# A change to a kernel

A Trainium2 kernel in Tile for eight cores. Each change is traced through the code before it is run; then its result is given, and at the end why.

## The inputs

From the reference program:

~~~python
D_MODEL = 1024
BATCH = 1
SEQ = 256
DEPTH = 1
DEC_BATCH = 1
DEC_SEQ = 2048
PAST_LEN = 128
CONV_WIDTH = D_MODEL // 2
CONV_GROUPS = 8
CONV_TAPS = 3
N_HEADS = 8
QK_NOPE_DIM = 64
QK_ROPE_DIM = 32
V_HEAD_DIM = 64
ATTN_WIDTH = N_HEADS * V_HEAD_DIM
Q_LORA_RANK = 384
KV_LORA_RANK = 256
MIX_WIDTH = CONV_WIDTH + ATTN_WIDTH
ROPE_THETA = 10000.0
Q_BLOCK = 128
NORM_EPS = 1e-6
SPLIT_SIZES = (CONV_WIDTH, CONV_WIDTH, CONV_WIDTH, CONV_WIDTH,
               Q_LORA_RANK, KV_LORA_RANK, QK_ROPE_DIM, ATTN_WIDTH)
IN_WIDTH = 4 * CONV_WIDTH + Q_LORA_RANK + KV_LORA_RANK + QK_ROPE_DIM + ATTN_WIDTH
kernel_name = "hymba_shortconv_mla_sandwich_encoder"
_drawn_inputs = setup_float32
def setup_float32(seed: int = 0) -> dict:
    key = jax.random.key(0)
    ks = jax.random.split(key, 12)
    f32 = jnp.float32
    nrm = lambda k, shp, scale: (jax.random.normal(k, shp, f32) * scale)
    return {
        "x_prompt": nrm(ks[0], (BATCH, SEQ, D_MODEL), 1.0),
        "x_sample": nrm(ks[1], (DEC_BATCH, DEC_SEQ, D_MODEL), 1.0),
        "norm_pre": 1.0 + nrm(ks[2], (DEPTH, D_MODEL), 0.02),
        "w_in": nrm(ks[3], (DEPTH, D_MODEL, IN_WIDTH), D_MODEL ** -0.5),
        "conv_w": nrm(ks[4], (DEPTH, CONV_TAPS, CONV_WIDTH), CONV_TAPS ** -0.5),
        "q_norm": 1.0 + nrm(ks[5], (DEPTH, Q_LORA_RANK), 0.02),
        "w_uq": nrm(ks[6], (DEPTH, Q_LORA_RANK, N_HEADS * (QK_NOPE_DIM + QK_ROPE_DIM)), Q_LORA_RANK ** -0.5),
        "kv_norm": 1.0 + nrm(ks[7], (DEPTH, KV_LORA_RANK), 0.02),
        "w_ukv": nrm(ks[8], (DEPTH, KV_LORA_RANK, N_HEADS * (QK_NOPE_DIM + V_HEAD_DIM)), KV_LORA_RANK ** -0.5),
        "w_out": nrm(ks[9], (DEPTH, MIX_WIDTH, D_MODEL), MIX_WIDTH ** -0.5),
        "norm_post": 1.0 + nrm(ks[10], (DEPTH, D_MODEL), 0.02),
    }
def setup_float32(seed=0):
    import zlib
    import numpy as np
    out = dict(_drawn_inputs(seed))
    spreads = {}
    factors = {'q_norm': 8.0, 'kv_norm': 8.0, 'norm_post': 4.123}
    for name, (base, spread) in spreads.items():
        noise = np.random.default_rng([zlib.crc32(name.encode()), seed]).standard_normal(out[name].shape)
        drawn = base * np.exp(spread * noise) if base else spread * noise
        out[name] = __import__('jax').numpy.asarray(drawn.astype(out[name].dtype))
    for name, factor in factors.items():
        out[name] = (out[name] * factor).astype(out[name].dtype)
    return out
def setup_inputs():
    return {k: jnp.asarray(v).astype(jnp.bfloat16) for k, v in setup_float32(0).items()}
~~~

## The kernel

This version passes the check below.

~~~python
import math
import numpy as np
import concourse.bass as bass
import concourse.tile as tile
from concourse.libnrt import PhysicalAddress, get_dma_mask_from_physical, logical_to_physical_core_id
from concourse import mybir
F32 = mybir.dt.float32
F16 = mybir.dt.float16
BF = mybir.dt.bfloat16
AF = mybir.ActivationFunctionType
ALU = mybir.AluOpType
AX = mybir.AxisListType
ENG = mybir.EngineType
D = 1024
NT = 292
NK = 290
PO = 258
H = 8
EPS = 1e-6
GROUPS = [list(range(8))]
def input_shard_spec():
    return {}
def _tables():
    inv = 1.0 / (10000.0 ** (np.arange(0, 32, 2, dtype=np.float32) / 32.0))
    tab = np.ones((8, 128, 2 * NT + 1), np.float32)
    for r in range(8):
        pos = np.zeros(NT, np.float32)
        pos[1:257] = r * 256 + np.arange(256)
        pos[259:291] = r * 32 + np.arange(32)
        ang = (pos[None, :] * inv[:, None].astype(np.float32)).astype(np.float32)
        c, s = np.cos(ang), np.sin(ang)
        for j in range(4):
            tab[r, 32 * j : 32 * j + 32, 0:NT] = np.concatenate([c, c])
            tab[r, 32 * j : 32 * j + 32, NT : 2 * NT] = np.concatenate([-s, s])
        if r == 0:
            tab[r, 35, 2 * NT] = 0.0
            tab[r, 1, 2 * NT] = 0.0
        if r == 7:
            tab[r, 0, 2 * NT] = 0.0
            tab[r, 34, 2 * NT] = 0.0
    return tab
def kernel(tc: tile.TileContext, ins: dict, outs: list) -> None:
    nc = tc.nc
    tab_d = nc.inline_tensor(_tables(), name="rope_tab")
    with (
        tc.sbuf_pool(name="cst", bufs=1) as cst,
        tc.sbuf_pool(name="wk", bufs=2) as wk,
        tc.psum_pool(name="ps", bufs=1) as ps,
        tc.manual_schedule(engines={ENG.PE, ENG.Activation, ENG.DVE, ENG.Pool, ENG.SP}),
    ):
        _body(tc, nc, ins, outs, tab_d, cst, wk, ps)
def _body(tc, nc, ins, outs, tab_d, cst, wk, ps):
    xs, xp = ins["x_sample"], ins["x_prompt"]
    w_in, w_uq, w_ukv, w_out = ins["w_in"], ins["w_uq"], ins["w_ukv"], ins["w_out"]
    y_p, y_s = outs
    state = {}
    def S():
        return ps.tile([128, 2, 512], F32, name="pS", tag="S", bufs=2)
    def Tt(dt=F32, shape=None):
        return ps.tile(shape or [128, 512], dt, name="pT", tag="T", bufs=2)
    def M(j, dt=F32, shape=None):
        return ps.tile(shape or [128, 512], dt, name=f"pM{j}", tag=f"M{j}")
    x_sb = [cst.tile([128, D], BF, name=f"x{i}") for i in range(3)]
    xpo = cst.tile([32, D], BF, name="xpo")
    rows = cst.tile([25, 128], BF, name="rows")
    tab = cst.tile([128, 2 * NT + 1], F32, name="tab")
    ident = cst.tile([128, 128], F16, name="ident")
    ident_b = cst.tile([128, 128], BF, name="ident_b")
    warm = cst.tile([128, 512], BF, name="warm", tag="cv")
    ones256 = cst.tile([128, 128], BF, name="ones256")
    ones128 = cst.tile([128, 128], BF, name="ones128")
    lnc = cst.tile([128, 1], F32, name="lnc")
    def wtile(n, name):
        return cst.tile([128, 8, n], BF, name=name, tag=name)
    wkv, wql = wtile(288, "wkv"), wtile(384, "wql")
    wza, wzc, wu, wc, wb = (wtile(512, nm) for nm in ("wza", "wzc", "wu", "wc", "wb"))
    wukv = cst.tile([128, 2, 1024], BF, name="wukv", tag="wukv")
    wuq = cst.tile([128, 3, 768], BF, name="wuq", tag="wuq")
    wo = cst.tile([128, 8, D], BF, name="wo")
    gpost = cst.tile([128, D], BF, name="gpost")
    def wload(eng, t, c0, c1):
        eng.dma_start(t[:], w_in[0, :, c0:c1].rearrange("(k p) c -> p k c", p=128))
    nc.vector.memset(warm[:], 0.0)
    nc.scalar.preload_act_table_set("natural_log_exp_and_others")
    nc.gpsimd.dma_start(rows[0:8, :], ins["norm_pre"][0].rearrange("(k p) -> k p", p=128))
    nc.gpsimd.dma_start(rows[8:11, :], ins["q_norm"][0].rearrange("(k p) -> k p", p=128))
    nc.gpsimd.dma_start(rows[11:13, :], ins["kv_norm"][0].rearrange("(k p) -> k p", p=128))
    nc.gpsimd.dma_start(rows[13:25, :], ins["conv_w"][0].rearrange("t (k p) -> (t k) p", p=128))
    pid = nc.partition_id([ENG.SP])
    pid_a = nc.partition_id([ENG.Activation])
    nc.sync.dma_start(x_sb[0][:], xs[0, bass.ds(pid * 256, 128), :])
    nc.scalar.dma_start(x_sb[1][:], xs[0, bass.ds(pid_a * 256 + 128, 128), :])
    nc.sync.dma_start(x_sb[2][2:34, :], xp[0, bass.ds(pid * 32, 32), :])
    wload(nc.scalar, wkv, 2432, 2720)
    nc.sync.dma_start(x_sb[2][0:1, :], xs[0, bass.ds((pid * 256 + 256) % 2048, 1), :])
    nc.sync.dma_start(x_sb[2][35:36, :], xs[0, bass.ds((pid * 256 + 2047) % 2048, 1), :])
    nc.sync.dma_start(x_sb[2][1:2, :], xp[0, bass.ds((pid * 32 + 255) % 256, 1), :])
    nc.sync.dma_start(x_sb[2][34:35, :], xp[0, bass.ds((pid * 32 + 32) % 256, 1), :])
    nc.sync.dma_start(tab[:], tab_d[bass.ds(pid, 1), :, :].rearrange("o p t -> (o p) t"))
    nc.sync.dma_start(wukv[:], w_ukv[0].rearrange("(k p) c -> p k c", p=128))
    wload(nc.sync, wql, 2048, 2432)
    nc.sync.dma_start(wuq[:], w_uq[0].rearrange("(k p) c -> p k c", p=128))
    wload(nc.sync, wza, 2720, 3232)
    wload(nc.sync, wzc, 1536, 2048)
    nc.sync.dma_start(xpo[:], xp[0, bass.ds(pid * 32, 32), :])
    nc.gpsimd.memset(ident[:], 0.0)
    nc.gpsimd.affine_select(
        out=ident[:], in_=ident[:], compare_op=ALU.not_equal, fill=1.0, base=0, pattern=[[-1, 128]], channel_multiplier=1
    )
    nc.vector.tensor_copy(ident_b[:], ident[:])
    nc.vector.memset(ones256[:], 1.0 / 256)
    nc.vector.memset(ones128[:], 1.0 / 128)
    nc.vector.memset(lnc[:], 0.5 * math.log(3.0) - 0.5 * math.log(96.0))
    KT = cst.tile([97, H, NK], F16, name="KT")
    V = cst.tile([128, 2, H, 65], BF, name="V")
    Vp = cst.tile([32, H, 65], BF, name="Vp")
    latkv = cst.tile([128, 2, 388], F16, name="latkv")
    sqkv = cst.tile([128, 2, NT], BF, name="sqkv")
    wkp = cst.tile([128, 8, 128], BF, name="wkp", tag="wkp")
    wk_c = cst.tile([128, 2, 512], BF, name="wk_c")
    wqn = cst.tile([128, 3, 512], BF, name="wqn", tag="wqn")
    wqp = cst.tile([128, 3, 2, 256], BF, name="wqp", tag="wqp")
    nc.vector.memset(latkv[:, :, NT:388], 0.0)
    nc.gpsimd.memset(wkp[:, :, 64:128], 0.0)
    nc.gpsimd.memset(KT[96:97, :, :], 1.0)
    nc.gpsimd.memset(V[:, :, :, 64:65], 1.0)
    nc.gpsimd.memset(Vp[:, :, 64:65], 1.0)
    nc.gpsimd.tensor_copy(wkp[:, :, 0:32], wkv[:, :, 256:288])
    nc.gpsimd.tensor_copy(wkp[:, :, 32:48], wkv[:, :, 272:288])
    nc.gpsimd.tensor_copy(wkp[:, :, 48:64], wkv[:, :, 256:272])
    for k in range(2):
        nc.gpsimd.tensor_copy(
            wk_c[:, k, :].rearrange("p (h d) -> p h d", d=64),
            wukv[:, k, :].rearrange("p (h e) -> p h e", e=128)[:, :, 0:64],
        )
    for k in range(3):
        src = wuq[:, k, :].rearrange("p (h e) -> p h e", e=96)
        pe = wqp[:, k, 0, :].rearrange("p (h e) -> p h e", e=32)
        sw = wqp[:, k, 1, :].rearrange("p (h e) -> p h e", e=32)
        nc.gpsimd.tensor_copy(pe, src[:, :, 64:96])
        nc.gpsimd.tensor_copy(sw[:, :, 0:16], src[:, :, 80:96])
        nc.gpsimd.tensor_copy(sw[:, :, 16:32], src[:, :, 64:80])
    for k in range(3):
        src = wuq[:, k, :].rearrange("p (h e) -> p h e", e=96)
        nc.gpsimd.tensor_copy(wqn[:, k, :].rearrange("p (h d) -> p h d", d=64), src[:, :, 0:64])
    pw = M(1)
    def spin(n):
        for _ in range(n):
            nc.tensor.matmul(pw[:], warm[:, 0:128], warm[:], start=True, stop=True)
    hT = cst.tile([128, 8, NT], F16, name="hT", tag="hT")
    scal = cst.tile([128, 25], F32, name="scal")
    sq_junk = cst.tile([128, D], BF, name="sq_junk")
    sq_junk2 = cst.tile([128, D], BF, name="sq_junk2", tag="gz")
    ss3 = [cst.tile([128, 1], F32, name=f"ssx{i}") for i in range(3)]
    ln3 = [cst.tile([128, 1], F32, name=f"lnx{i}") for i in range(3)]
    rs3 = [cst.tile([128, 1], F32, name=f"rsx{i}") for i in range(3)]
    dg3 = [cst.tile([128, 128], F16, name=f"dg{i}", tag=f"y{i}0") for i in range(3)]
    sizes = (128, 128, 36)
    def x_rstd(i):
        n = sizes[i]
        nc.scalar.activation(ln3[i][:n, :], ss3[i][:n, :], AF.Ln, scale=1.0 / D, bias=EPS)
        nc.scalar.activation(rs3[i][:n, :], ln3[i][:n, :], AF.Exp, scale=-0.5)
    def x_sq(i):
        n = sizes[i]
        nc.scalar.activation(sq_junk[:n, :], x_sb[i][:n, :], AF.Square, accum_out=ss3[i][:n, :])
    def x_diag(i):
        n = sizes[i]
        if i == 2:
            nc.vector.tensor_mul(rs3[i][:n, :], rs3[i][:n, :], tab[:n, 2 * NT : 2 * NT + 1])
        nc.vector.tensor_scalar_mul(dg3[i][:n, :n], ident[:n, :n], rs3[i][:n, 0:1])
    def x_t(i):
        n = sizes[i]
        pt = S()[:].rearrange("p a (b t) -> p (a b) t", t=128)
        for k in range(8):
            nc.tensor.matmul(
                pt[:, k, 0:n], x_sb[i][:n, k * 128 : (k + 1) * 128], dg3[i][:n, :n], start=True, stop=True
            )
        return pt
    def g_mul(dst, src, k0, k1):
        gb = scal[:, k0:k1].unsqueeze(2)
        nc.vector.tensor_tensor(dst, src, gb.to_broadcast(list(dst.shape)), ALU.mult)
    spin(10)
    pr = M(0, BF, [128, 32])
    nc.tensor.transpose(pr[:, 0:25], rows[:, :], ident_b[0:25, 0:25])
    nc.vector.scalar_tensor_tensor(
        sq_junk2[:], x_sb[1][:], 1.0, x_sb[1][:], ALU.mult, ALU.mult, accum_out=ss3[1][:]
    )
    nc.vector.tensor_copy(scal[:], pr[:, 0:25])
    x_sq(0)
    x_rstd(0)
    x_rstd(1)
    x_diag(0)
    pt = x_t(0)
    spin(2)
    x_diag(1)
    g_mul(hT[:, :, 1:129], pt, 0, 8)
    pt = x_t(1)
    spin(3)
    x_sq(2)
    x_rstd(2)
    x_diag(2)
    g_mul(hT[:, 0:4, 129:257], pt[:, 0:4, :], 0, 4)
    for k in range(4, 8):
        nc.scalar.activation(hT[:, k, 129:257], pt[:, k, :], AF.Copy, scale=scal[:, k : k + 1])
    pt = x_t(2)
    g_mul(hT[:, :, 257:292], pt[:, :, 0:35], 0, 8)
    g_mul(hT[:, :, 0:1], pt[:, :, 35:36], 0, 8)
    def proj(out, w, c):
        for k in range(8):
            nc.tensor.matmul(out, w[:, k, c * 128 : (c + 1) * 128], hT[:, k, :], start=(k == 0), stop=(k == 7))
    def proj2(w, jj):
        p = S()
        for e in range(2):
            proj(p[:, e, 0:NT], w, 2 * jj + e)
        return p
    rk = cst.tile([128, NT], F32, name="rk")
    mq = cst.tile([128, NT], F32, name="mq")
    latq = cst.tile([128, 3, NT], F16, name="latq")
    sqq = cst.tile([128, 3, NT], BF, name="sqq")
    kr = cst.tile([32, 2, NT], F32, name="kr")
    kpe = cst.tile([32, NT], F16, name="kpe")
    pkv = S()
    for k in range(2):
        proj(pkv[:, k, 0:NT], wkv, k)
    nc.scalar.activation(sqkv[:], pkv[:, :, 0:NT], AF.Square)
    pkp = M(0)
    proj(pkp[:, 0:NT], wkp, 0)
    nc.vector.tensor_tensor(kr[:, 0, :], pkp[0:32, 0:NT], tab[0:32, 0:NT], ALU.mult)
    nc.vector.tensor_tensor(kr[:, 1, :], pkp[32:64, 0:NT], tab[32:64, NT : 2 * NT], ALU.mult)
    pss = M(1)
    for k in range(2):
        nc.tensor.matmul(pss[:, 0:NT], ones256[:], sqkv[:, k, :], start=(k == 0), stop=(k == 1))
    nc.scalar.activation(rk[:], pss[:, 0:NT], AF.Ln, bias=EPS)
    nc.scalar.activation(rk[:], rk[:], AF.Exp, scale=-0.5)
    pqs = [Tt()[:, 0:NT], Tt()[:, 0:NT]]
    for k in range(2):
        proj(pqs[k], wql, k)
        nc.scalar.activation(sqq[:, k, :], pqs[k], AF.Square)
    for k in range(2):
        nc.vector.scalar_tensor_tensor(
            latkv[:, k, 0:NT], pkv[:, k, 0:NT], scal[:, 11 + k : 12 + k], rk[:], ALU.mult, ALU.mult
        )
    nc.vector.tensor_tensor(kpe[:], kr[:, 0, :], kr[:, 1, :], ALU.add)
    nc.vector.tensor_copy(KT[64:96, :, :], kpe[:, 1 : 1 + NK].unsqueeze(1).to_broadcast([32, H, NK]))
    def k_up(jj):
        pk = S()
        for j2 in range(2):
            j = 2 * jj + j2
            for k in range(2):
                nc.tensor.matmul(
                    pk[:, j2, 0:NT], wk_c[:, k, j * 128 : (j + 1) * 128], latkv[:, k, 0:NT],
                    start=(k == 0), stop=(k == 1),
                )
        nc.vector.tensor_copy(KT[0:64, 4 * jj : 4 * jj + 3 : 2, :], pk[0:64, :, 1 : 1 + NK])
        nc.scalar.activation(KT[0:64, 4 * jj + 1 : 4 * jj + 4 : 2, :], pk[64:128, :, 1 : 1 + NK], AF.Copy)
    def v_up(j, p):
        o = (1, 129, 259)[j]
        for k in range(2):
            nc.tensor.matmul(
                p[:, :], latkv[:, k, o : o + 128],
                wukv[:, k, :].rearrange("p (h e) -> p h e", e=128)[:, :, 64:128],
                start=(k == 0), stop=(k == 1),
            )
    k_up(0)
    k_up(1)
    pqs.append(M(0)[:, 0:NT])
    proj(pqs[2], wql, 2)
    nc.scalar.activation(sqq[:, 2, :], pqs[2], AF.Square)
    pza = S()
    proj(pza[:, 0, 0:NT], wza, 0)
    pssq = M(1)
    for k in range(3):
        nc.tensor.matmul(pssq[:, 0:NT], ones128[:], sqq[:, k, :], start=(k == 0), stop=(k == 2))
    nc.scalar.activation(mq[:], pssq[:, 0:NT], AF.Ln, bias=3 * EPS)
    nc.scalar.activation(mq[:], mq[:], AF.Exp, scale=-0.5, bias=lnc[:, 0:1])
    for k in range(3):
        nc.vector.scalar_tensor_tensor(
            latq[:, k, :], pqs[k], scal[:, 8 + k : 9 + k], mq[:], ALU.mult, ALU.mult
        )
    proj(pza[:, 1, 0:NT], wza, 1)
    gz = cst.tile([128, 4, NT], BF, name="gz", tag="gz")
    gc = cst.tile([128, 4, NT], BF, name="gc")
    nc.scalar.activation(gz[:, 0:2, :], pza[:, :, 0:NT], AF.Silu)
    QT = cst.tile([97, H, NK], F16, name="QT")
    rab = cst.tile([128, 2, 2, NT], F16, name="rab", tag="rab")
    ra, rb = rab[:, 0], rab[:, 1]
    mixT = cst.tile([128, 8, NK], BF, name="mixT")
    cu = cst.tile([128, 4, NT], BF, name="cu", tag="wkp")
    cv = cst.tile([128, 4, NK], BF, name="cv", tag="cv")
    u_sb = cst.tile([128, 4, NT], BF, name="u_sb")
    def q_pe(e, dst, t0):
        p = S()
        for j in range(2):
            for k in range(3):
                nc.tensor.matmul(
                    p[:, j, 0:NT], wqp[:, k, e, j * 128 : j * 128 + 128], latq[:, k, :], start=(k == 0), stop=(k == 2)
                )
        nc.vector.tensor_tensor(
            dst, p[:, :, 0:NT], tab[:, t0 : t0 + NT].unsqueeze(1).to_broadcast([128, 2, NT]), ALU.mult
        )
    def q_nope(jj):
        p = S()
        for j2 in range(2):
            j = 2 * jj + j2
            for k in range(3):
                nc.tensor.matmul(
                    p[:, j2, 0:NT], wqn[:, k, j * 128 : j * 128 + 128], latq[:, k, :], start=(k == 0), stop=(k == 2)
                )
        nc.vector.tensor_copy(QT[0:64, 4 * jj : 4 * jj + 3 : 2, :], p[0:64, :, 1 : 1 + NK])
        nc.scalar.activation(QT[0:64, 4 * jj + 1 : 4 * jj + 4 : 2, :], p[64:128, :, 1 : 1 + NK], AF.Copy)
    def gate(w, dst, jj):
        p = proj2(w, jj)
        nc.scalar.activation(dst[:, 2 * jj : 2 * jj + 2, :], p[:, :, 0:NT], AF.Silu)
    def conv_u(j):
        p = Tt()
        proj(p[:, 0:NT], wu, j)
        nc.scalar.activation(u_sb[:, j, :], p[:, 0:NT], AF.Copy)
    def conv_c(j):
        p = S()
        proj(p[:, 0, 0:NT], wc, j)
        wt = [scal[:, 13 + 4 * t + j : 14 + 4 * t + j] for t in range(3)]
        nc.vector.tensor_tensor(cu[:, j, :], p[:, 0, 0:NT], u_sb[:, j, :], ALU.mult)
        nc.vector.tensor_scalar_mul(cv[:, j, :], cu[:, j, 0:NK], wt[0])
        nc.vector.scalar_tensor_tensor(cv[:, j, :], cu[:, j, 1 : 1 + NK], wt[1], cv[:, j, :], ALU.mult, ALU.add)
        nc.vector.scalar_tensor_tensor(cv[:, j, :], cu[:, j, 2 : 2 + NK], wt[2], cv[:, j, :], ALU.mult, ALU.add)
        nc.gpsimd.tensor_mul(cv[:, j, :], cv[:, j, :], gc[:, j, 1 : 1 + NK])
    def conv_b(j):
        p = S()
        proj(p[:, 0, 0:NT], wb, j)
        nc.vector.tensor_tensor(mixT[:, j, :], p[:, 0, 1 : 1 + NK], cv[:, j, :], ALU.mult)
    gate(wza, gz, 1)
    q_pe(0, ra, 0)
    q_pe(1, rb, NT)
    for h in range(H):
        sl = slice(32 * (h % 4), 32 * (h % 4) + 32)
        nc.vector.tensor_tensor(
            QT[64:96, h, :], ra[sl, h // 4, 1 : 1 + NK], rb[sl, h // 4, 1 : 1 + NK], ALU.add
        )
    pv01 = S()
    v_up(0, pv01[:, 0])
    v_up(1, pv01[:, 1])
    nc.scalar.activation(V[:, :, :, 0:64], pv01[:].rearrange("p b (h d) -> p b h d", d=64), AF.Copy)
    pv2 = S()
    v_up(2, pv2[:, 0])
    nc.vector.tensor_copy(Vp[:, :, 0:64], pv2[0:32, 0, :].rearrange("p (h d) -> p h d", d=64))
    KTa = cst.tile([97, 8, H, NK], F16, name="KTa")
    Va = cst.tile([128, 8, 2, H, 65], BF, name="Va")
    Vpa = cst.tile([128, 2, H, 65], BF, name="Vpa")
    with tc.collective(replica_groups=GROUPS, shared_outs=[KTa[:], Va[:], Vpa[:]], sems=2) as cc:
        n = cc.remote_dma_broadcast_einops(
            KTa[:].rearrange("p r h t -> p r (h t)"), KT[:].rearrange("p h t -> p (h t)"),
            remote_sem=cc.sems[0], repeat="R p f -> S p R f",
        )
        wload(nc.gpsimd, wu, 0, 512)
        m = cc.remote_dma_broadcast_einops(
            Va[:].rearrange("p r b h d -> p r (b h d)"), V[:].rearrange("p b h d -> p (b h d)"),
            remote_sem=cc.sems[1], repeat="R p f -> S p R f",
        )
        m += cc.remote_dma_broadcast_einops(
            Vpa[:].rearrange("p a h d -> p a (h d)"), Vp[:].rearrange("p h d -> p (h d)"),
            remote_sem=cc.sems[1], repeat="R (a p) f -> S (R p) a f", sizes={"a": 2},
        )
        wload(nc.gpsimd, wc, 1024, 1536)
        wload(nc.gpsimd, wb, 512, 1024)
        nc.gpsimd.dma_start(wo[:], w_out[0].rearrange("(k p) c -> p k c", p=128))
        nc.gpsimd.dma_start(gpost[:], ins["norm_post"][0].partition_broadcast(128))
        cc.wait_inc(cc.sems[0], n, acquire=[KTa[:]])
        cc.wait_inc(cc.sems[1], m, acquire=[Va[:], Vpa[:]])
    q_nope(0)
    gate(wzc, gc, 0)
    q_nope(1)
    units = [(b, h) for b in range(2) for h in range(H)]
    att_all = cst.tile([128, 3, 512], BF, name="att_all", tag="wukv")
    att = [att_all[:, 0], att_all[:, 1]]
    att_p = att_all[0:32, 2]
    PTa = cst.tile([128, 2, 16, 128], BF, name="PTa", tag="wza")
    PTb = cst.tile([128, 16, 128], BF, name="PTb", tag="wql")
    PTs = [PTa[:, 0], PTa[:, 1], PTb[:]]
    PT = {}
    om = [M(j) for j in range(2)]
    def s_pass(i, c):
        b, h = units[i]
        if c == 0:
            state[i] = wk.tile([128, 2], F32, name="nm2", bufs=4)
        nm2 = state[i]
        p = S()
        for e in range(2):
            r = 4 * c + 2 * e
            nc.tensor.matmul(
                p[:, e, :], QT[0:96, h, b * 128 : b * 128 + 128], KTa[0:96, r : r + 2, h, 0:256],
                start=True, stop=True,
            )
        nc.vector.tensor_reduce(
            nm2[:, c : c + 1], p[:].rearrange("p a b -> p (a b)"), AX.X, ALU.max, negate=True
        )
        if c == 1:
            nm = wk.tile([128, 1], F16, name="nm", bufs=4)
            nc.vector.tensor_tensor(nm[:], nm2[:, 0:1], nm2[:, 1:2], ALU.min)
            state[i] = nm
    def row(i):
        b, h = units[i]
        pm = om[1 - (max(i - 2, 0) // 4) % 2][:, 384:512]
        nc.tensor.matmul(pm, state[i][:, 0:1].to_broadcast([128, 128]), ident[:], start=True, stop=True)
        nc.scalar.activation(QT[96:97, h, b * 128 : b * 128 + 128], pm[96:97, :], AF.Copy)
    def st_pass(i, c):
        b, h = units[i]
        pt = PTs[i % 3]
        PT[i] = pt
        p = Tt()
        for e in range(4):
            kt = 4 * c + e
            r, hf = kt // 2, kt % 2
            nc.tensor.matmul(
                p[:, e * 128 : e * 128 + 128], KTa[0:97, r, h, hf * 128 : hf * 128 + 128],
                QT[0:97, h, b * 128 : b * 128 + 128], start=True, stop=True,
            )
        nc.scalar.activation(
            pt[:, 4 * c : 4 * c + 4, :], p[:].rearrange("p (k q) -> p k q", q=128), AF.Exp
        )
    def pv(i, half):
        b, h = units[i]
        hh = h % 4
        o, pt = om[(i // 4) % 2][:, 0:260].rearrange("p (h d) -> p h d", d=65), PT[i]
        for kt in range(8 * half, 8 * half + 8):
            nc.tensor.matmul(
                o[:, hh, :], pt[:, kt, :], Va[:, kt // 2, kt % 2, h, :], start=(kt == 0), stop=(kt == 15)
            )
        if hh == 3 and half == 1:
            rc = wk.tile([128, 4], F32, name="rc")
            nc.vector.reciprocal(rc[:], o[:, :, 64])
            nc.vector.tensor_tensor(
                att[b][:, (h - 3) * 64 : (h + 1) * 64].rearrange("p (h d) -> p h d", d=64),
                o[:, :, 0:64], rc[:].unsqueeze(2).to_broadcast([128, 4, 64]), ALU.mult,
            )
    def att_t(b, g):
        pm = ps.tile([128, 2, 128], BF, name="pA", tag="T" if (b, g) == (1, 1) else "S", bufs=2)
        for e in range(2):
            c = 2 * g + e
            nc.tensor.transpose(pm[:, e, :], att[b][:, c * 128 : (c + 1) * 128], ident_b[:])
        nc.vector.tensor_tensor(
            mixT[:, 4 + 2 * g : 6 + 2 * g, b * 128 : b * 128 + 128], pm[:],
            gz[:, 2 * g : 2 * g + 2, 1 + b * 128 : 129 + b * 128], ALU.mult,
        )
    KTp = cst.tile([97, 2, H, 128], F16, name="KTp", tag="wuq")
    for a in range(2):
        nc.gpsimd.tensor_copy(
            KTp[:, a, :, :].rearrange("p h (r t) -> p h r t", t=16),
            KTa[:, :, :, PO + a * 16 : PO + a * 16 + 16].rearrange("p r h t -> p h r t"),
        )
    pst = {}
    def p_s():
        p = S()[:, 0]
        for h in range(H):
            nc.tensor.matmul(
                p[(h % 4) * 32 : (h % 4) * 32 + 32, (h // 4) * 256 : (h // 4) * 256 + 256],
                QT[0:96, h, PO : PO + 32], KTa[0:96, :, h, PO : PO + 32],
                start=True, stop=True, tile_position=(0, (h % 4) * 32), skip_group_check=True,
            )
        nm = cst.tile([128, 2], F16, name="nmp")
        nc.vector.tensor_reduce(nm[:], p.rearrange("p (g k) -> p g k", g=2), AX.X, ALU.max, negate=True)
        pst["nm"] = nm
    def p_row():
        pm = Tt()
        for g in range(2):
            nc.tensor.matmul(
                pm[:, g * 128 : g * 128 + 128], pst["nm"][:, g : g + 1].to_broadcast([128, 128]), ident[:],
                start=True, stop=True,
            )
        nc.scalar.activation(
            QT[96:97, :, PO : PO + 32], pm[96:97, 0:256].rearrange("p (h q) -> p h q", q=32), AF.Copy
        )
    def p_st():
        p = Tt()
        for a in range(2):
            for h in range(H):
                i = a * 8 + h
                nc.tensor.matmul(
                    p[:, i * 32 : i * 32 + 32], KTp[0:97, a, h, :],
                    QT[0:97, h, PO : PO + 32], start=True, stop=True,
                )
        ptp = cst.tile([128, 16, 32], BF, name="ptp")
        nc.scalar.activation(ptp[:], p[:].rearrange("p (k q) -> p k q", q=32), AF.Exp)
        pst["pt"] = ptp
    def p_pv():
        p = S()
        for h in range(H):
            for a in range(2):
                nc.tensor.matmul(
                    p[0:32, h // 4, (h % 4) * 65 : (h % 4) * 65 + 65], pst["pt"][:, a * 8 + h, :],
                    Vpa[:, a, h, :], start=(a == 0), stop=(a == 1),
                )
        rc = cst.tile([32, 2, 4], F32, name="rcp")
        ov = p[0:32, :, 0:260].rearrange("p g (h d) -> p g h d", d=65)
        nc.vector.reciprocal(rc[:], ov[:, :, :, 64])
        for g in range(2):
            nc.vector.tensor_tensor(
                att_p[:, g * 256 : g * 256 + 256].rearrange("p (h d) -> p h d", d=64),
                ov[:, g, :, 0:64], rc[:, g, :].unsqueeze(2).to_broadcast([32, 4, 64]), ALU.mult,
            )
    def p_t():
        pm = ps.tile([128, 4, 32], BF, name="pA", tag="S", bufs=2)
        for c in range(4):
            nc.tensor.transpose(pm[:, c, :], att_p[:, c * 128 : (c + 1) * 128], ident_b[0:32, 0:32])
        nc.vector.tensor_tensor(
            mixT[:, 4:8, PO : PO + 32], pm[:], gz[:, :, PO + 1 : PO + 33], ALU.mult
        )
    Y = [[cst.tile([128, 512], BF, name=f"Y{i}{e}", tag=f"y{i}{e}") for e in range(2)] for i in range(3)]
    Ya = [
        [cst.tile([128, 8, 512], BF, name=f"Ya{i}{e}", tag=(("wu", "wc"), ("wb", "wzc"))[i][e]) for e in range(2)]
        for i in range(2)
    ]
    Ya2 = cst.tile([128, 2, D], BF, name="Ya2", tag="hT")
    po = {}
    yt = [cst.tile([128, D], BF, name=f"yt{i}", tag=("wqn", "wqp", "rab")[i]) for i in range(3)]
    def out_mm(i, e, ks):
        n, o = ((128, 0), (128, 128), (32, PO))[i]
        if i not in po:
            p = S()
            po[i] = [p[:, 0], p[:, 1]]
        for k in ks:
            nc.tensor.matmul(
                po[i][e][:n, :], mixT[:, k, o : o + n], wo[:, k, e * 512 : e * 512 + 512],
                start=(k == 0), stop=(k == 7),
            )
    def out_sq(i, e):
        n = (128, 128, 32)[i]
        if e == 0:
            state["ss", i] = wk.tile([128, 2], F32, name="ss2")
        nc.scalar.activation(
            sq_junk[:n, e * 512 : e * 512 + 512], po[i][e][:n, :], AF.Square, accum_out=state["ss", i][:n, e : e + 1]
        )
    def out_norm(i):
        n = (128, 128, 32)[i]
        ss, p = state["ss", i], po[i]
        s1 = wk.tile([128, 1], F32, name="ss")
        lnv = wk.tile([128, 1], F32, name="lnv")
        rstd = wk.tile([128, 1], F32, name="rstd")
        nc.vector.tensor_tensor(s1[:n, :], ss[:n, 0:1], ss[:n, 1:2], ALU.add)
        nc.scalar.activation(lnv[:n, :], s1[:n, :], AF.Ln, scale=1.0 / D, bias=EPS)
        nc.scalar.activation(rstd[:n, :], lnv[:n, :], AF.Exp, scale=-0.5)
        t = yt[i]
        xin = x_sb[i] if i < 2 else xpo
        for e in range(2):
            es = slice(e * 512, e * 512 + 512)
            nc.vector.scalar_tensor_tensor(t[:n, es], p[e][:n, :], rstd[:n, 0:1], gpost[:n, es], ALU.mult, ALU.mult)
            nc.vector.tensor_tensor(Y[i][e][:n, :], t[:n, es], xin[:n, es], ALU.add)
    n = len(units)
    extra = {}
    for i, f in enumerate(
        [(conv_u, 0), (conv_u, 1), (conv_c, 0), (conv_c, 1), (conv_u, 2), (conv_b, 0), (conv_c, 2), (conv_u, 3),
         (conv_b, 1), (conv_c, 3), (conv_b, 2), (conv_b, 3)]
    ):
        extra[i] = f
    def unit(i):
        late = (0, 1)[i - n + 2] if i >= n - 2 else None
        st_pass(i, 0)
        if i == n - 1:
            out_sq(0, 0)
            out_sq(0, 1)
            out_norm(0)
        if i + 2 < n:
            s_pass(i + 2, 0)
        st_pass(i, 1)
        if i + 1 < n and i % 4 != 1:
            row(i + 1)
        if i >= 1:
            pv(i - 1, 0)
        if late is not None:
            out_mm(late, 0, range(6 if late else 8))
        if i in extra:
            extra[i][0](extra[i][1])
        st_pass(i, 2)
        if i + 1 < n and i % 4 == 1:
            row(i + 1)
        if i + 2 < n:
            s_pass(i + 2, 1)
        if i >= 1:
            pv(i - 1, 1)
        st_pass(i, 3)
        if late is not None:
            out_mm(late, 1, range(6 if late else 8))
        if i in (5, 9, 13):
            att_t(units[i - 2][0], units[i - 2][1] // 4)
        if i == 4:
            p_s()
        if i == 5:
            p_row()
        if i == 6:
            p_st()
        if i == 7:
            p_pv()
        if i == 8:
            p_t()
    s_pass(0, 0)
    s_pass(0, 1)
    gate(wzc, gc, 1)
    nc.scalar.preload_act_table_set("natural_log_exp_and_others")
    s_pass(1, 0)
    s_pass(1, 1)
    row(0)
    for i in range(12):
        unit(i)
    shared = [t[:] for y in Ya for t in y] + [Ya2[:]]
    with tc.collective(replica_groups=GROUPS, shared_outs=shared, sems=5) as cc2:
        for i in range(12, n):
            unit(i)
        pv(n - 1, 0)
        pv(n - 1, 1)
        out_mm(2, 0, range(4))
        att_t(1, 1)
        out_mm(2, 0, (4, 5))
        for e in range(2):
            out_mm(1, e, (6, 7))
            out_sq(1, e)
        out_norm(1)
        out_mm(2, 0, (6, 7))
        out_mm(2, 1, range(8))
        out_sq(2, 0)
        out_sq(2, 1)
        out_norm(2)
        ys = y_s[0].rearrange("(r b p) d -> b p r d", b=2, p=128)
        store = nc.sync.dma_start
        pieces = ((0, 0, 0), (0, 1, 1), (1, 0, 2), (1, 1, 3), (2, 0, 4), (2, 1, 4))
        for arm in tc.SwitchCoreId([ENG.Pool, ENG.SP]):
            rank = arm.logical % 8
            phys = [
                logical_to_physical_core_id(arm.logical - rank + r, arm.node_id_4, trn_type="TRN2") for r in range(8)
            ]
            masks = [get_dma_mask_from_physical(p, phys[0]) for p in phys]
            if rank == 0:
                inc = [0] * 5
                for r in range(1, 8):
                    for _, _, sem in pieces:
                        inc[sem] += bin(masks[r]).count("1")
                cc2.wait_entry_barrier(synchronizes=shared)
                for i, e, sem in pieces:
                    es = slice(e * 512, e * 512 + 512)
                    if i < 2:
                        store(ys[i, :, 0, es], Y[i][e][:])
                        cc2.wait_inc(cc2.sems[sem], inc[sem], acquire=[Ya[i][e][:]])
                        store(ys[i, :, 1:8, es], Ya[i][e][:, 0:7, :])
                    else:
                        store(y_p[0, 0:32, es], Y[2][e][:32, :])
                        if e == 1:
                            cc2.wait_inc(cc2.sems[sem], inc[sem], acquire=[Ya2[:]])
                            store(y_p[0, 32:128, :], Ya2[32:128, 0, :])
                            store(y_p[0, 128:256, :], Ya2[:, 1, :])
            else:
                pa = PhysicalAddress.from_phys(phys[0], node_id=arm.node_id_4)
                for i, e, sem in pieces:
                    if i < 2:
                        dst, src = Ya[i][e][:, rank - 1, :], Y[i][e][:]
                    else:
                        q = 32 * (rank % 4)
                        dst, src = Ya2[q : q + 32, rank // 4, e * 512 : e * 512 + 512], Y[2][e][:32, :]
                    cc2.remote_dma(
                        dst, src, remote_sem=cc2.sems[sem], pid=pa.pnc, routing_id=pa.rid, dma_engine_mask=masks[rank]
                    )
~~~

## The check

Each version is built for the chip and then run in the instruction-level simulator with its race detector on. The run must end, and the outputs must be finite and agree with the reference within bounds. A version can fail by a data race, a semaphore race, a deadlock, NaN or inf, wrong values, a read of memory that it has not written, or a refusal by the build. The simulator fills memory that was never written with NaN and refuses most reads of bytes that still belong to an earlier tile. Tile gives a tile its slot at its first write; tiles of one tag take their slots in the order in which the code first writes them, while other ready work may be reordered; a deadlock over slots is found when the kernel is built.

## Change 1, to the kernel above

~~~diff
--- before.py
+++ after.py
@@ -42,14 +42,15 @@
 def kernel(tc: tile.TileContext, ins: dict, outs: list) -> None:
     nc = tc.nc
     tab_d = nc.inline_tensor(_tables(), name="rope_tab")
+    fold_d = nc.inline_tensor(np.tile(np.eye(32, dtype=np.float32), (4, 4)), name="fold32")
     with (
         tc.sbuf_pool(name="cst", bufs=1) as cst,
         tc.sbuf_pool(name="wk", bufs=2) as wk,
         tc.psum_pool(name="ps", bufs=1) as ps,
         tc.manual_schedule(engines={ENG.PE, ENG.Activation, ENG.DVE, ENG.Pool, ENG.SP}),
     ):
-        _body(tc, nc, ins, outs, tab_d, cst, wk, ps)
-def _body(tc, nc, ins, outs, tab_d, cst, wk, ps):
+        _body(tc, nc, ins, outs, tab_d, fold_d, cst, wk, ps)
+def _body(tc, nc, ins, outs, tab_d, fold_d, cst, wk, ps):
     xs, xp = ins["x_sample"], ins["x_prompt"]
     w_in, w_uq, w_ukv, w_out = ins["w_in"], ins["w_uq"], ins["w_ukv"], ins["w_out"]
     y_p, y_s = outs
@@ -61,7 +62,9 @@
     def M(j, dt=F32, shape=None):
         return ps.tile(shape or [128, 512], dt, name=f"pM{j}", tag=f"M{j}")
     x_sb = [cst.tile([128, D], BF, name=f"x{i}") for i in range(3)]
-    xpo = cst.tile([32, D], BF, name="xpo")
+    xpo = cst.tile([128, 256], BF, name="xpo")
+    gpo = cst.tile([128, 256], BF, name="gpo")
+    fold = cst.tile([128, 128], F32, name="fold")
     rows = cst.tile([25, 128], BF, name="rows")
     tab = cst.tile([128, 2 * NT + 1], F32, name="tab")
     ident = cst.tile([128, 128], F16, name="ident")
@@ -102,7 +105,11 @@
     nc.sync.dma_start(wuq[:], w_uq[0].rearrange("(k p) c -> p k c", p=128))
     wload(nc.sync, wza, 2720, 3232)
     wload(nc.sync, wzc, 1536, 2048)
-    nc.sync.dma_start(xpo[:], xp[0, bass.ds(pid * 32, 32), :])
+    nc.sync.dma_start(fold[:], fold_d[:, :])
+    for j in range(4):
+        js = slice(256 * j, 256 * j + 256)
+        nc.sync.dma_start(xpo[32 * j : 32 * j + 32, :], xp[0, bass.ds(pid * 32, 32), js])
+        nc.sync.dma_start(gpo[32 * j : 32 * j + 32, :], ins["norm_post"][0][js].partition_broadcast(32))
     nc.gpsimd.memset(ident[:], 0.0)
     nc.gpsimd.affine_select(
         out=ident[:], in_=ident[:], compare_op=ALU.not_equal, fill=1.0, base=0, pattern=[[-1, 128]], channel_multiplier=1
@@ -251,8 +258,10 @@
                     pk[:, j2, 0:NT], wk_c[:, k, j * 128 : (j + 1) * 128], latkv[:, k, 0:NT],
                     start=(k == 0), stop=(k == 1),
                 )
-        nc.vector.tensor_copy(KT[0:64, 4 * jj : 4 * jj + 3 : 2, :], pk[0:64, :, 1 : 1 + NK])
-        nc.scalar.activation(KT[0:64, 4 * jj + 1 : 4 * jj + 4 : 2, :], pk[64:128, :, 1 : 1 + NK], AF.Copy)
+        for e in range(2):
+            sl = slice(64 * e, 64 * e + 64)
+            nc.vector.tensor_copy(KT[0:64, 4 * jj + e, :], pk[sl, 0, 1 : 1 + NK])
+            nc.scalar.activation(KT[0:64, 4 * jj + 2 + e, :], pk[sl, 1, 1 : 1 + NK], AF.Copy)
     def v_up(j, p):
         o = (1, 129, 259)[j]
         for k in range(2):
@@ -285,6 +294,7 @@
     rab = cst.tile([128, 2, 2, NT], F16, name="rab", tag="rab")
     ra, rb = rab[:, 0], rab[:, 1]
     mixT = cst.tile([128, 8, NK], BF, name="mixT")
+    tap = cst.tile([128, 3, NK], F32, name="tap", tag="wqp")
     cu = cst.tile([128, 4, NT], BF, name="cu", tag="wkp")
     cv = cst.tile([128, 4, NK], BF, name="cv", tag="cv")
     u_sb = cst.tile([128, 4, NT], BF, name="u_sb")
@@ -306,8 +316,10 @@
                 nc.tensor.matmul(
                     p[:, j2, 0:NT], wqn[:, k, j * 128 : j * 128 + 128], latq[:, k, :], start=(k == 0), stop=(k == 2)
                 )
-        nc.vector.tensor_copy(QT[0:64, 4 * jj : 4 * jj + 3 : 2, :], p[0:64, :, 1 : 1 + NK])
-        nc.scalar.activation(QT[0:64, 4 * jj + 1 : 4 * jj + 4 : 2, :], p[64:128, :, 1 : 1 + NK], AF.Copy)
+        for e in range(2):
+            sl = slice(64 * e, 64 * e + 64)
+            nc.vector.tensor_copy(QT[0:64, 4 * jj + e, :], p[sl, 0, 1 : 1 + NK])
+            nc.scalar.activation(QT[0:64, 4 * jj + 2 + e, :], p[sl, 1, 1 : 1 + NK], AF.Copy)
     def gate(w, dst, jj):
         p = proj2(w, jj)
         nc.scalar.activation(dst[:, 2 * jj : 2 * jj + 2, :], p[:, :, 0:NT], AF.Silu)
@@ -320,10 +332,11 @@
         proj(p[:, 0, 0:NT], wc, j)
         wt = [scal[:, 13 + 4 * t + j : 14 + 4 * t + j] for t in range(3)]
         nc.vector.tensor_tensor(cu[:, j, :], p[:, 0, 0:NT], u_sb[:, j, :], ALU.mult)
-        nc.vector.tensor_scalar_mul(cv[:, j, :], cu[:, j, 0:NK], wt[0])
-        nc.vector.scalar_tensor_tensor(cv[:, j, :], cu[:, j, 1 : 1 + NK], wt[1], cv[:, j, :], ALU.mult, ALU.add)
-        nc.vector.scalar_tensor_tensor(cv[:, j, :], cu[:, j, 2 : 2 + NK], wt[2], cv[:, j, :], ALU.mult, ALU.add)
-        nc.gpsimd.tensor_mul(cv[:, j, :], cv[:, j, :], gc[:, j, 1 : 1 + NK])
+        for t in range(3):
+            nc.gpsimd.tensor_scalar_mul(tap[:, t, :], cu[:, j, t : t + NK], wt[t])
+        nc.gpsimd.tensor_add(tap[:, 0, :], tap[:, 0, :], tap[:, 1, :])
+        nc.gpsimd.tensor_add(tap[:, 0, :], tap[:, 0, :], tap[:, 2, :])
+        nc.gpsimd.tensor_mul(cv[:, j, :], tap[:, 0, :], gc[:, j, 1 : 1 + NK])
     def conv_b(j):
         p = S()
         proj(p[:, 0, 0:NT], wb, j)
@@ -333,16 +346,16 @@
     q_pe(1, rb, NT)
     for h in range(H):
         sl = slice(32 * (h % 4), 32 * (h % 4) + 32)
-        nc.vector.tensor_tensor(
+        (nc.vector if h < 4 else nc.gpsimd).tensor_tensor(
             QT[64:96, h, :], ra[sl, h // 4, 1 : 1 + NK], rb[sl, h // 4, 1 : 1 + NK], ALU.add
         )
-    pv01 = S()
-    v_up(0, pv01[:, 0])
-    v_up(1, pv01[:, 1])
-    nc.scalar.activation(V[:, :, :, 0:64], pv01[:].rearrange("p b (h d) -> p b h d", d=64), AF.Copy)
-    pv2 = S()
-    v_up(2, pv2[:, 0])
-    nc.vector.tensor_copy(Vp[:, :, 0:64], pv2[0:32, 0, :].rearrange("p (h d) -> p h d", d=64))
+    pv0, pv1, pv2 = M(0), M(1), Tt()
+    v_up(0, pv0)
+    v_up(1, pv1)
+    v_up(2, pv2)
+    nc.scalar.activation(V[:, 0, :, 0:64], pv0[:, :].rearrange("p (h d) -> p h d", d=64), AF.Copy)
+    nc.scalar.activation(V[:, 1, :, 0:64], pv1[:, :].rearrange("p (h d) -> p h d", d=64), AF.Copy)
+    nc.vector.tensor_copy(Vp[:, :, 0:64], pv2[0:32, :].rearrange("p (h d) -> p h d", d=64))
     KTa = cst.tile([97, 8, H, NK], F16, name="KTa")
     Va = cst.tile([128, 8, 2, H, 65], BF, name="Va")
     Vpa = cst.tile([128, 2, H, 65], BF, name="Vpa")
@@ -368,6 +381,8 @@
         cc.wait_inc(cc.sems[1], m, acquire=[Va[:], Vpa[:]])
     q_nope(0)
     gate(wzc, gc, 0)
+    gate(wzc, gc, 1)
+    nc.scalar.preload_act_table_set("natural_log_exp_and_others")
     q_nope(1)
     units = [(b, h) for b in range(2) for h in range(H)]
     att_all = cst.tile([128, 3, 512], BF, name="att_all", tag="wukv")
@@ -504,60 +519,74 @@
         nc.vector.tensor_tensor(
             mixT[:, 4:8, PO : PO + 32], pm[:], gz[:, :, PO + 1 : PO + 33], ALU.mult
         )
-    Y = [[cst.tile([128, 512], BF, name=f"Y{i}{e}", tag=f"y{i}{e}") for e in range(2)] for i in range(3)]
+    Y = [[cst.tile([128, 512], BF, name=f"Y{i}{e}", tag=f"y{i}{e}") for e in range(2)] for i in range(2)]
+    Y2 = cst.tile([128, 256], BF, name="Y2", tag="y20")
     Ya = [
         [cst.tile([128, 8, 512], BF, name=f"Ya{i}{e}", tag=(("wu", "wc"), ("wb", "wzc"))[i][e]) for e in range(2)]
         for i in range(2)
     ]
-    Ya2 = cst.tile([128, 2, D], BF, name="Ya2", tag="hT")
+    Ya2 = cst.tile([128, 7, 256], BF, name="Ya2", tag="wkv")
     po = {}
     yt = [cst.tile([128, D], BF, name=f"yt{i}", tag=("wqn", "wqp", "rab")[i]) for i in range(3)]
     def out_mm(i, e, ks):
-        n, o = ((128, 0), (128, 128), (32, PO))[i]
         if i not in po:
             p = S()
             po[i] = [p[:, 0], p[:, 1]]
         for k in ks:
             nc.tensor.matmul(
-                po[i][e][:n, :], mixT[:, k, o : o + n], wo[:, k, e * 512 : e * 512 + 512],
+                po[i][e], mixT[:, k, i * 128 : i * 128 + 128], wo[:, k, e * 512 : e * 512 + 512],
                 start=(k == 0), stop=(k == 7),
             )
-    def out_sq(i, e):
-        n = (128, 128, 32)[i]
-        if e == 0:
-            state["ss", i] = wk.tile([128, 2], F32, name="ss2")
-        nc.scalar.activation(
-            sq_junk[:n, e * 512 : e * 512 + 512], po[i][e][:n, :], AF.Square, accum_out=state["ss", i][:n, e : e + 1]
-        )
-    def out_norm(i):
-        n = (128, 128, 32)[i]
-        ss, p = state["ss", i], po[i]
-        s1 = wk.tile([128, 1], F32, name="ss")
+    def out_norm(i, w):
+        p = po[i]
+        ss = [wk.tile([128, 1], F32, name=f"sso{e}") for e in range(2)]
+        bias = wk.tile([128, 1], F32, name="bias")
         lnv = wk.tile([128, 1], F32, name="lnv")
         rstd = wk.tile([128, 1], F32, name="rstd")
-        nc.vector.tensor_tensor(s1[:n, :], ss[:n, 0:1], ss[:n, 1:2], ALU.add)
-        nc.scalar.activation(lnv[:n, :], s1[:n, :], AF.Ln, scale=1.0 / D, bias=EPS)
-        nc.scalar.activation(rstd[:n, :], lnv[:n, :], AF.Exp, scale=-0.5)
+        for e in range(2):
+            nc.scalar.activation(sq_junk[:, e * 512 : e * 512 + 512], p[e], AF.Square, accum_out=ss[e][:])
+        nc.vector.tensor_scalar(bias[:], ss[0][:], 1.0 / D, EPS, ALU.mult, ALU.add)
+        nc.scalar.activation(lnv[:], ss[1][:], AF.Ln, scale=1.0 / D, bias=bias[:, 0:1])
+        nc.scalar.activation(rstd[:], lnv[:], AF.Exp, scale=-0.5)
         t = yt[i]
-        xin = x_sb[i] if i < 2 else xpo
-        for e in range(2):
-            es = slice(e * 512, e * 512 + 512)
-            nc.vector.scalar_tensor_tensor(t[:n, es], p[e][:n, :], rstd[:n, 0:1], gpost[:n, es], ALU.mult, ALU.mult)
-            nc.vector.tensor_tensor(Y[i][e][:n, :], t[:n, es], xin[:n, es], ALU.add)
+        for c in range(0, D, w):
+            cs, e, es = slice(c, c + w), c // 512, slice(c % 512, c % 512 + w)
+            nc.vector.scalar_tensor_tensor(t[:, cs], p[e][:, es], rstd[:, 0:1], gpost[:, cs], ALU.mult, ALU.mult)
+            nc.vector.tensor_tensor(Y[i][e][:, es], t[:, cs], x_sb[i][:, cs], ALU.add)
+    def p_out():
+        p = S()[:, 0, 0:256]
+        for k in range(8):
+            for j in range(4):
+                nc.tensor.matmul(
+                    p[32 * j : 32 * j + 32, :], mixT[:, k, PO : PO + 32], wo[:, k, 256 * j : 256 * j + 256],
+                    start=(k == 0), stop=(k == 7), tile_position=(0, 32 * j), skip_group_check=True,
+                )
+        ss = wk.tile([128, 1], F32, name="sso0")
+        nc.scalar.activation(sq_junk[:, 0:256], p, AF.Square, accum_out=ss[:])
+        pst["po"], pst["ss"] = p, ss
+    def p_norm():
+        pf = Tt()
+        nc.tensor.matmul(pf[:, 0:1], fold[:], pst["ss"][:], start=True, stop=True)
+        lnv = wk.tile([128, 1], F32, name="lnv")
+        rstd = wk.tile([128, 1], F32, name="rstd")
+        nc.scalar.activation(lnv[:], pf[:, 0:1], AF.Ln, scale=1.0 / D, bias=EPS)
+        nc.scalar.activation(rstd[:], lnv[:], AF.Exp, scale=-0.5)
+        t = yt[2][:, 0:256]
+        nc.vector.scalar_tensor_tensor(t, pst["po"], rstd[:, 0:1], gpo[:], ALU.mult, ALU.mult)
+        nc.vector.tensor_tensor(Y2[:], t, xpo[:], ALU.add)
     n = len(units)
     extra = {}
     for i, f in enumerate(
-        [(conv_u, 0), (conv_u, 1), (conv_c, 0), (conv_c, 1), (conv_u, 2), (conv_b, 0), (conv_c, 2), (conv_u, 3),
-         (conv_b, 1), (conv_c, 3), (conv_b, 2), (conv_b, 3)]
+        [(conv_u, 2), (conv_c, 0), (conv_u, 3), (conv_c, 1), (conv_b, 0), (conv_c, 2), (conv_b, 1), (conv_c, 3),
+         (conv_b, 2), None, (conv_b, 3)]
     ):
-        extra[i] = f
+        if f:
+            extra[i] = f
     def unit(i):
         late = (0, 1)[i - n + 2] if i >= n - 2 else None
         st_pass(i, 0)
         if i == n - 1:
-            out_sq(0, 0)
-            out_sq(0, 1)
-            out_norm(0)
+            out_norm(0, 512)
         if i + 2 < n:
             s_pass(i + 2, 0)
         st_pass(i, 1)
@@ -591,36 +620,32 @@
             p_pv()
         if i == 8:
             p_t()
+        if i == 11:
+            p_out()
+        if i == 12:
+            p_norm()
     s_pass(0, 0)
     s_pass(0, 1)
-    gate(wzc, gc, 1)
-    nc.scalar.preload_act_table_set("natural_log_exp_and_others")
+    conv_u(0)
     s_pass(1, 0)
+    conv_u(1)
     s_pass(1, 1)
     row(0)
     for i in range(12):
         unit(i)
     shared = [t[:] for y in Ya for t in y] + [Ya2[:]]
-    with tc.collective(replica_groups=GROUPS, shared_outs=shared, sems=5) as cc2:
+    with tc.collective(replica_groups=GROUPS, shared_outs=shared, sems=7) as cc2:
         for i in range(12, n):
             unit(i)
         pv(n - 1, 0)
         pv(n - 1, 1)
-        out_mm(2, 0, range(4))
         att_t(1, 1)
-        out_mm(2, 0, (4, 5))
         for e in range(2):
             out_mm(1, e, (6, 7))
-            out_sq(1, e)
-        out_norm(1)
-        out_mm(2, 0, (6, 7))
-        out_mm(2, 1, range(8))
-        out_sq(2, 0)
-        out_sq(2, 1)
-        out_norm(2)
+        out_norm(1, 256)
         ys = y_s[0].rearrange("(r b p) d -> b p r d", b=2, p=128)
         store = nc.sync.dma_start
-        pieces = ((0, 0, 0), (0, 1, 1), (1, 0, 2), (1, 1, 3), (2, 0, 4), (2, 1, 4))
+        pieces = [(2, 0, 256, 0), (0, 0, 512, 1), (0, 512, 512, 2)] + [(1, 256 * q, 256, 3 + q) for q in range(4)]
         for arm in tc.SwitchCoreId([ENG.Pool, ENG.SP]):
             rank = arm.logical % 8
             phys = [
@@ -628,31 +653,29 @@
             ]
             masks = [get_dma_mask_from_physical(p, phys[0]) for p in phys]
             if rank == 0:
-                inc = [0] * 5
-                for r in range(1, 8):
-                    for _, _, sem in pieces:
-                        inc[sem] += bin(masks[r]).count("1")
+                inc = sum(bin(m).count("1") for m in masks[1:])
                 cc2.wait_entry_barrier(synchronizes=shared)
-                for i, e, sem in pieces:
-                    es = slice(e * 512, e * 512 + 512)
+                for i, c, w, sem in pieces:
+                    es = slice(c % 512, c % 512 + w)
                     if i < 2:
-                        store(ys[i, :, 0, es], Y[i][e][:])
-                        cc2.wait_inc(cc2.sems[sem], inc[sem], acquire=[Ya[i][e][:]])
-                        store(ys[i, :, 1:8, es], Ya[i][e][:, 0:7, :])
+                        store(ys[i, :, 0, c : c + w], Y[i][c // 512][:, es])
+                        dst = Ya[i][c // 512][:, 0:7, es]
+                        cc2.wait_inc(cc2.sems[sem], inc, acquire=[dst])
+                        store(ys[i, :, 1:8, c : c + w], dst)
                     else:
-                        store(y_p[0, 0:32, es], Y[2][e][:32, :])
-                        if e == 1:
-                            cc2.wait_inc(cc2.sems[sem], inc[sem], acquire=[Ya2[:]])
-                            store(y_p[0, 32:128, :], Ya2[32:128, 0, :])
-                            store(y_p[0, 128:256, :], Ya2[:, 1, :])
+                        cc2.wait_inc(cc2.sems[sem], inc, acquire=[Ya2[:]])
+                        for j in range(4):
+                            js, ps_ = slice(256 * j, 256 * j + 256), slice(32 * j, 32 * j + 32)
+                            store(y_p[0, 0:32, js], Y2[ps_, :])
+                            store(y_p[0, 32:256, js].rearrange("(r t) c -> t r c", t=32), Ya2[ps_, :, :])
             else:
                 pa = PhysicalAddress.from_phys(phys[0], node_id=arm.node_id_4)
-                for i, e, sem in pieces:
+                for i, c, w, sem in pieces:
+                    es = slice(c % 512, c % 512 + w)
                     if i < 2:
-                        dst, src = Ya[i][e][:, rank - 1, :], Y[i][e][:]
+                        dst, src = Ya[i][c // 512][:, rank - 1, es], Y[i][c // 512][:, es]
                     else:
-                        q = 32 * (rank % 4)
-                        dst, src = Ya2[q : q + 32, rank // 4, e * 512 : e * 512 + 512], Y[2][e][:32, :]
+                        dst, src = Ya2[:, rank - 1, :], Y2[:]
                     cc2.remote_dma(
                         dst, src, remote_sem=cc2.sems[sem], pid=pa.pnc, routing_id=pa.rid, dma_engine_mask=masks[rank]
                     )
~~~

### Trace

1. Diff in order.
 - `fold_d`: a 128×128 F32 constant passed to `_body`.
 - `xpo` becomes [128,256]; `gpo` and `fold` are new; nine loads on SP.
 - `k_up`, `q_nope`: PSUM copies split by bank, DVE on bank 0, ACT on bank 1.
 - `tap` [128,3,290] F32 in tag `wqp`; the taps of `conv_c` move to GpSimd.
 - rope sums of heads 4..7 move to GpSimd.
 - `pv0, pv1, pv2` take M0, M1 and T in place of two S tiles.
 - `gate(wzc, gc, 1)` and the table preload move before `q_nope(1)`.
 - `Y2` in tag `y20`; `Ya2` [128,7,256] in tag `wkv`.
 - `out_norm(i, w)` absorbs `out_sq`; `p_out`, `p_norm` are new, in units 11 and 12.
 - `extra` is reordered; `conv_u(0)`, `conv_u(1)` move before unit 0.
 - `cc2` has 7 semaphores, new `pieces`, acquires of column slices, new stores.

2. New constants. `np.tile(np.eye(32), (4, 4))` gives fold[p,m]=1 where p%32==m%32. Block j of `xpo` holds this core's 32 prompt rows, columns 256j..256j+255; `gpo` holds the same columns of `norm_post`. For j=0, 1 and 3 the partitions are 0..31, 32..63, 96..127, so all 128 are written before `p_norm`. Space shrinks: `xpo` 2048→512 bytes, `gpo` and `fold` add 512 each, `wqp` grows 3072→3480, `y20` shrinks by 512 and `y21` (1024) goes.

3. `k_up` for jj=0: matmul block j=0 holds head 0 on partitions 0..63 and head 1 on 64..127. `KT[0:64, 4 * jj + e, :]` from `pk[sl, 0, ...]` takes heads 0 and 1; `4 * jj + 2 + e` from bank 1 takes 2 and 3. For jj=1 they are 4..7. Every head is written once, and the two engines read different banks, which the Trainium skill's PSUM page permits at the same time. `q_nope` has identical indices.

4. Can GpSimd do `QT[64:96, h, :]` from `ra[sl, h // 4, ...]`? Heads 4..7 read partitions 0, 32, 64, 96 and write at 64. All operands are SBUF, both inputs start together, and starts are multiples of 32. The input and output quadrants differ for three heads. The skill says that core k serves its 16 partitions of an instruction; it states no prohibition on an output start that differs from the input start. Both inputs come from DVE, so Tile orders them. Some legality risk stays here.

5. `conv_c`. Trip j=0: three `tensor_scalar_mul` write tap rows 0..2 from `cu[:, 0, t : t + 290]`; the last slice ends at 292, inside `cu`. Weights are scal columns 13, 17, 21; for j=3 they are 16, 20, 24. The two adds give the same convolution, and the multiply writes `cv[:, j, :]`, the only operand `conv_b` needs. No operand is PSUM, as GpSimd requires. Does a later Pool instruction see stale bytes? The operands stay on the same partitions, and Tile tracks the accesses. Tag `wqp`: `wqp` is last read by `q_pe`, `tap` runs units 1..7, `yt[1]` is first written in `out_norm(1)`; that order needs no cycle.

6. Order of `extra`: conv_u(2), conv_c(0), conv_u(3), conv_c(1), conv_b(0), conv_c(2), conv_b(1), conv_c(3), conv_b(2), None, conv_b(3). conv_u(0), (1) precede unit 0; every conv_c follows its conv_u and every conv_b its conv_c. Both halves of `gc` exist before unit 0. `if f:` keeps None out. The last use of wu, wc and wb, by conv_b(3) in unit 10, precedes `cc2`. Both Silu gates precede the preload, so Exp follows it.

7. `pv0`, `pv1`, `pv2`. M0 was last `pqs[2]`, read for `latq`; M1 was `pssq`, read by Ln; the two T tiles are read for `latq` too. Those readers come before `v_up`, whose copies release the tiles before `om`, which takes M0 and M1 next. V blocks 0 and 1 are each copied whole, and `pv2[0:32, :]` supplies `Vp`. No wait turns backwards.

8. `p_out`, unit 11. `mixT[:, 0:4, PO:]` is finished by conv_b(3) in unit 10, `mixT[:, 4:8, PO:]` by `p_t` in unit 8. For k=0 the four matmuls with start write partitions 0, 32, 64, 96 of one bank. Does each start clear the others' sums? The skill's PSUM page confines the clear to the quadrants written, and groups in different quadrants are independent; the four column tiles share row position 0. k=3 accumulates, k=7 ends. Square then gives `ss` on all 128 partitions.

9. The S tile of `p_out` lives until `p_norm` at the end of unit 12. Meanwhile `s_pass(14, 0)` and `s_pass(14, 1)` need S slots, with two in all. Does the second wait for `p_out`'s slot, whose reader sits later on DVE? The first s_pass tile dies at its `tensor_reduce`, issued on DVE before the second pass, so its slot is free again. With slots taken from a free pool, no cycle forms. A strict rotation would deadlock, but the printed lines do not impose one. Unit 12 has no `extra` and no `att_t`, so no third tile intrudes.

10. `p_norm`: fold.T @ ss is an F32 by F32 matmul, giving each partition the four-block sum of its row. Ln with scale 1/1024 and EPS, then Exp at −0.5, is the previous formula. `yt[2]` reuses `rab`, read out long before. `Y2` reuses `dg3[2]`'s slot, likewise finished. The multiply has one PSUM tensor and one SBUF tensor.

11. `out_norm`: bias = ss0/1024 + EPS, then Ln(ss1/1024 + bias), the same sum. w=256 visits c=0, 256, 512, 768 with e=0,0,1,1 and es starts 0,256,0,256; w=512 visits both halves. `sso0` with two buffers serves `p_out` and two norms in turn.

12. Semaphores: sems 0, 1, 2, 3..6, one piece each. Each of seven senders adds popcount(mask), so `inc` summed over `masks[1:]` is the exact total. The former doubling on sem 4 is gone. Can a wait for Ya10's first half be met by the second? They use sems 3 and 4, with disjoint columns.

13. Stores: `Ya2[ps_, :, :]` is [32,7,256], and `y_p[0, 32:256, js]` as t r c is [32,7,256]; rank 1 lands on rows 32..63, rank 7 on 224..255. `Y2` goes to rows 0..31. For Ya slices, `acquire=[dst]` names exactly the bytes read next; row 7 of the Ya tiles is neither sent nor stored. `Ya2` in `wkv` needs 3584 of 4608 bytes, and wkv's readers end early.

14. No trip produced a fault. The riskiest new access is `p_out`'s S tile held across two score passes, closed by the `tensor_reduce` that frees the intervening slot before the second pass. The partition-shifted GpSimd add and the sliced acquires are lesser risks. The forecast is a pass.

Verdict before the run: it passes the check (chance of passing: 77 in 100).

### Result

The version passed the check.

## Why change 1 passed

A near version read memory that it had not written, or went out of bounds:

~~~text
concourse.bass_interp.WorkerFailure: Worker process crashed during simulation: 1 (exit code 1), 2 (exit code 1), 3 (exit code 1), 4 (exit code 1), 5 (exit code 1), 6 (exit code 1), 7 (exit code 1), 8 (exit code 1)
Worker 1 raised RuntimeError: Attempt to read data for sbuf tensor mixT_410 (id: 66) accessed memory that's uninitialized
(The other workers' errors are in this exception's `raised`, and on stderr.)
~~~

From that version to this one:

~~~diff
--- before.py
+++ after.py
@@ -621,7 +621,7 @@
         if i == 8:
             p_t()
-        if i == 9:
+        if i == 11:
             p_out()
-        if i == 10:
+        if i == 12:
             p_norm()
     s_pass(0, 0)
~~~

The near version breaks at `p_out`. Its matmuls read `mixT[:, k, PO : PO + 32]` for all eight k. Columns 258 to 289 of blocks 0..3 are written only by `conv_b`, and those of blocks 4..7 by `p_t`.

The new `extra` list puts `(conv_b, 2)` at index 8, `None` at 9 and `(conv_b, 3)` at index 10. `p_t` runs at `if i == 8:`. So block 3 is the last written, in unit 10, and `if i == 11:` puts `p_out` after it, with `if i == 12:` for `p_norm`.

The near version differs only in those two guards: `p_out` at the end of unit 9, `p_norm` at the end of unit 10. In unit 9, `mixT[:, 3, 258:290]` had no writer yet, because `conv_b(3)` is traced one unit later. Tile orders a read after the writes that precede it in the code; a later write is made to wait for the read instead. The k=3 matmuls therefore read bytes never written, and every worker failed; the one message printed names `mixT_410`, "uninitialized". The rule comes from the check's text and that message: a version can fail by a read of memory that it has not written.

The trace in hindsight. The forecast was right. Step 8 decided it: it names `conv_b(3)` in unit 10 and `p_t` in unit 8 as the writers of what `p_out` reads in unit 11, which is what the near version broke. Step 14, though, ranks the S tile as riskiest, not this order.

One clause of step 5 is too wide. It calls `cv[:, j, :]` "the only operand `conv_b` needs", but `conv_b` multiplies it by its own projection `p`, which lies in PSUM; `cv[:, j, :]` is all that it needs from `conv_c`. Nothing in the verdict rested on that clause. Step 10's count is right: `pst["po"]` is the one PSUM tensor, `gpo` the one SBUF tensor, and `rstd` a per-partition scalar. 

Step 9 rested on a guess about the slot pool; the passing build settles that no deadlock arises. The pass also settles, for the checker only, step 4's doubt about the shifted GpSimd output. The chip: not run.

To carry over. When a change moves a consumer into an unrolled schedule, list the unit in which each slice it reads is written, and check that the last of them precedes the consumer in code order.
